# A change to a kernel

A Trainium2 kernel in raw Bass. Each change is traced through the code before it is run; then its result is given, and at the end why.

## The inputs

From the reference program:

~~~python
D_MODEL = 2048
BATCH = 1
SEQ = 256
DEPTH = 1
DEC_BATCH = 8
DEC_SEQ = 4
PAST_LEN = 2048
PAGE_SIZE = 128
A_HEADS = 8
A_DK = 128
A_DV = 128
A_KEY_WIDTH = A_HEADS * A_DK
A_WIDTH = A_HEADS * A_DV
HGRN_CHUNK = 64
B_HEADS = 16
B_KV_HEADS = 4
B_GROUP = B_HEADS // B_KV_HEADS
B_HD = 64
B_WIDTH = B_HEADS * B_HD
B_KV_WIDTH = B_KV_HEADS * B_HD
WINDOW = 128
ATTN_SCALE = 1.0 / math.sqrt(B_HD)
NEG_LOGIT = -1e30
LB_FLOOR = 1e-20
N_BUCKETS = 32
MAX_DISTANCE = 128
MIX_WIDTH = A_WIDTH + B_WIDTH
SPLIT_POINTS = (A_KEY_WIDTH,
                2 * A_KEY_WIDTH,
                2 * A_KEY_WIDTH + A_WIDTH,
                2 * A_KEY_WIDTH + 2 * A_WIDTH,
                2 * A_KEY_WIDTH + 2 * A_WIDTH + B_WIDTH,
                2 * A_KEY_WIDTH + 2 * A_WIDTH + B_WIDTH + B_KV_WIDTH)
IN_WIDTH = 2 * A_KEY_WIDTH + 2 * A_WIDTH + B_WIDTH + 2 * B_KV_WIDTH
D_FF = ((8 * D_MODEL // 3 + 255) // 256) * 256
RMS_EPS = 1e-6
_drawn_inputs = setup_inputs
def setup_inputs(seed: int = 0) -> dict:
    key = jax.random.key(seed)
    ks = jax.random.split(key, 20)
    w = min(WINDOW, PAST_LEN)
    def nrm(k, shape, scale):
        return scale * jax.random.normal(k, shape, jnp.float32)
    return {
        'x_prompt': nrm(ks[0], (BATCH, SEQ, D_MODEL), 1.0),
        'x_sample': nrm(ks[1], (DEC_BATCH, DEC_SEQ, D_MODEL), 1.0),
        'cache_k': nrm(ks[2], (DEPTH, DEC_BATCH, w, B_KV_HEADS, B_HD), 1.0),
        'cache_v': nrm(ks[3], (DEPTH, DEC_BATCH, w, B_KV_HEADS, B_HD), 1.0),
        'state_hgrn': nrm(ks[4], (DEPTH, DEC_BATCH, A_HEADS, A_DK, A_DV), 0.5),
        'norm_mix': 1.0 + nrm(ks[5], (DEPTH, D_MODEL), 0.02),
        'w_in': nrm(ks[6], (DEPTH, D_MODEL, IN_WIDTH), D_MODEL ** -0.5),
        'lower_bounds': 1.0 + nrm(ks[7], (DEPTH, A_KEY_WIDTH), 0.1),
        'hgrn_norm': 1.0 + nrm(ks[8], (DEPTH, A_DV), 0.02),
        'q_norm': 1.0 + nrm(ks[9], (DEPTH, B_HD), 0.02),
        'k_norm': 1.0 + nrm(ks[10], (DEPTH, B_HD), 0.02),
        'attn_sinks': nrm(ks[11], (DEPTH, B_HEADS), 0.5),
        'rel_bias_table': nrm(ks[12], (N_BUCKETS, B_HEADS), 0.5),
        'w_out': nrm(ks[13], (DEPTH, MIX_WIDTH, D_MODEL), MIX_WIDTH ** -0.5),
        'norm_ffn': 1.0 + nrm(ks[14], (DEPTH, D_MODEL), 0.02),
        'w_gate': nrm(ks[15], (DEPTH, D_MODEL, D_FF), D_MODEL ** -0.5),
        'w_up': nrm(ks[16], (DEPTH, D_MODEL, D_FF), D_MODEL ** -0.5),
        'w_down': nrm(ks[17], (DEPTH, D_FF, D_MODEL), D_FF ** -0.5),
    }
def setup_inputs(seed=0):
    import zlib
    import numpy as np
    out = dict(_drawn_inputs(seed))
    spreads = {}
    factors = {'hgrn_norm': 6.212, 'q_norm': 26.227, 'attn_sinks': 82.73, 'norm_ffn': 4.018}
    for name, (base, spread) in spreads.items():
        noise = np.random.default_rng([zlib.crc32(name.encode()), seed]).standard_normal(out[name].shape)
        drawn = base * np.exp(spread * noise) if base else spread * noise
        out[name] = __import__('jax').numpy.asarray(drawn.astype(out[name].dtype))
    for name, factor in factors.items():
        out[name] = (out[name] * factor).astype(out[name].dtype)
    return out
~~~

## The kernel

This version passes the check below. Parts that the changes do not touch are left out, as marked.

~~~python
import math
from contextlib import ExitStack
import numpy as np
import concourse.bass as bass
from concourse import mybir
F32 = mybir.dt.float32
F32R = mybir.dt.float32r
U8 = mybir.dt.uint8
ALU = mybir.AluOpType
ACT = mybir.ActivationFunctionType
AX = mybir.AxisListType
P = 128
D = 2048
KD = D // P
TP = 256
NB, LB = 8, 4
TS = NB * LB
T = TP + TS
NTT = 3
AH = 8
BH, KVH, G, HD = 16, 4, 4, 64
WIN = 128
# ... lines 23 to 33 left out
FC = 4
# ... lines 35 to 47 left out
S_LV = 29
# ... lines 49 to 57 left out
LEVELS = [0, 1, 2, 4, 8, 16, 32, 64]
NG, HG = 2, 4
# ... lines 60 to 67 left out
def constants():
# ... lines 69 to 73 left out
    own = np.zeros((P, NB), np.float32)
# ... lines 75 to 89 left out
def layer_kernel(nc, x_prompt, x_sample, cache_k, cache_v, state_hgrn, norm_mix, w_in, lower_bounds, hgrn_norm,
# ... lines 91 to 101 left out
    with ExitStack() as ctx:
# ... lines 103 to 114 left out
        reg_qkf = sb("reg_qkf", [P, 3 * 8 * T])
        reg_g = sb("reg_g", [P, 8, T])
        reg_v = sb("reg_v", [P, 3072])
        reg_a = sb("reg_a", [P, 3072])
        reg_t = sb("reg_t", [P, 2016])
# ... lines 120 to 131 left out
        own = small[:, 256:264]
        xT = reg_x[:, :].rearrange("p (k t) -> p k t", k=KD)
        xtok = reg_qkf[:, 0:NTT * D].rearrange("p (j d) -> p j d", j=NTT)
        q_a = reg_qkf[:, 0:8 * T].rearrange("p (h t) -> p h t", h=AH)
        k_a = reg_qkf[:, 8 * T:16 * T].rearrange("p (h t) -> p h t", h=AH)
        f_a = reg_qkf[:, 16 * T:24 * T].rearrange("p (h t) -> p h t", h=AH)
# ... lines 138 to 148 left out
        NK = WIN + TS
# ... lines 150 to 174 left out
        a_cross = reg_a[:, 2048:3072].rearrange("p (h t) -> p h t", h=AH)
# ... lines 176 to 188 left out
        acc = [ctx.enter_context(nc.psum_tensor(f"acc{i}", [P, 512], F32)) for i in range(4)]
        mx = ctx.enter_context(nc.psum_tensor("mx", [P, 4, 512], F32))
        x_slot = [mx[:, i, 0:T] for i in range(4)] + [acc[1][:, 0:T], acc[2][:, 0:T]]
        sp_bank = [mx[:, 2, 0:256], mx[:, 3, 0:256], acc[2][:, 0:256], acc[3][:, 0:256]]
        x_in = [[sem(f"x_in{j}_{half}") for half in range(2 if j < 2 else 1)] for j in range(NTT)]
# ... lines 194 to 197 left out
        masks_in = sem("masks_in")
# ... lines 199 to 283 left out
        lv_done = sem("lv_done")
        lv_kept = sem("lv_kept")
        lv_next = sem("lv_next")
        at_zero = sem("at_zero")
# ... lines 288 to 366 left out
        def _(sp):
            sp.dma_start(small[:, :], c_small).then_inc(small_in, 16)
            for half in range(2):
                cols = slice(1024 * half, 1024 * half + 1024)
                for j in range(2):
                    sp.dma_start(xtok[:, j, cols], x_prompt[0, P * j:P * j + P, cols]).then_inc(x_in[j][half], 16)
                if half == 0:
                    sp.dma_start(xtok[0:TS, 2, :], x_sample.rearrange("b l d -> (b l) d")).then_inc(x_in[2][0], 16)
# ... lines 375 to 381 left out
            for s in range(S_O, S_FFN):
                half, m = divmod(s - S_O, 8)
# ... lines 384 to 395 left out
            def store_y(cols):
                for j in range(2):
                    sp.dma_start(y_prompt[0, P * j:P * j + P, cols], xtok[:, j, cols]).then_inc(y_out, 16)
                sp.dma_start(y_sample.rearrange("b l d -> (b l) d")[:, cols], xtok[0:TS, 2, cols]).then_inc(y_out, 16)
# ... lines 400 to 409 left out
        def _(pool):
# ... lines 411 to 419 left out
            pool.dma_start(masks[:, :], c_masks).then_inc(masks_in, 16)
            pool.wait_ge(ones_set, 1)
            nc.gpsimd.memset(table[32:33, :], NEG).then_inc(at_zero, 1)
            pool.wait_ge(at_zero, 1)
# ... lines 424 to 451 left out
            for n in range(2 * KVH):
# ... lines 453 to 455 left out
                cols = slice(0, 2 * WIN) if j else slice(WIN, 2 * WIN)
                width = 2 * WIN if j else WIN
                sc = scores[:, n % 2, :, cols]
                nc.gpsimd.tensor_tensor(sc, sc, st[:, n % 2, 4, :].unsqueeze(2).broadcast_to([P, G, width]),
                                        ALU.mult).then_inc(sc_probs, 1)
# ... lines 461 to 483 left out
            nc.gpsimd.memset(reg_a[:, :], 0.0).then_inc(at_zero, 1)
            nc.gpsimd.memset(a_s, 0.0).then_inc(at_zero, 1)
# ... lines 486 to 491 left out
            def store_state(u):
                pool.wait_ge(s0_new, HG * u + HG)
# ... lines 494 to 520 left out
            pool.wait_ge(ps_out, 16 * AH // 2)
# ... lines 522 to 534 left out
        def _(act):
# ... lines 536 to 569 left out
            def evacuate(s):
# ... lines 571 to 577 left out
                elif s < S_Q:
# ... lines 579 to 581 left out
                    nc.scalar.activation(f_a[:, h, :], f_a[:, h, :], ACT.Sigmoid).then_inc(f_sig, 1)
                elif s < S_I:
                    h = s - S_Q
                    act.wait_ge(z_made, AH + h + 1)
                    if h >= 2:
                        act.wait_ge(q_made, h - 1)
                    nc.scalar.activation(sig[:, h % 2, :], q_a[:, h, :], ACT.Sigmoid).then_inc(q_sig, 1)
                elif s < S_G:
# ... lines 590 to 595 left out
                    nc.scalar.activation(iT[:, h % 2, 0:TP], acc[bank_in(s)][:, 0:TP], ACT.Copy).then_inc(i_copied, 1)
                elif s < S_O:
                    h = s - S_G
                    act.wait_ge(z_made, 2 * AH + h + 1)
# ... lines 600 to 609 left out
            def token_major():
# ... lines 611 to 616 left out
                nc.scalar.activation(v_tok[0:TS, 2, :], mx[0:TS, 1, 0:256], ACT.Copy).then_inc(vk_tok, 1)
                nc.scalar.activation(k_tok[0:TS, 1, :], mx[0:TS, 1, 256:512], ACT.Copy).then_inc(vk_tok, 1)
            def exps(n):
                j = n % 2
                cols = slice(0, 2 * WIN) if j else slice(WIN, 2 * WIN)
# ... lines 622 to 642 left out
            def q_to_rows():
# ... lines 644 to 651 left out
                for n in range(2):
                    nc.scalar.activation(kT_cache[:, n, :, WIN:NK], kvT[:, 0:2, TP:T], ACT.Copy).then_inc(kn_copied, 1)
# ... lines 654 to 670 left out
            def s_out_copy():
# ... lines 672 to 677 left out
                nc.scalar.activation(mix_h[:, :, TP:T], s_out, ACT.Copy).then_inc(so_copied, 1)
# ... lines 679 to 689 left out
            def sampled_out_copy(g):
                act.wait_ge(o_t, g + 1)
                nc.scalar.activation(q_a[:, HG * g:HG * g + HG, TP:T],
                                     sp_bank[3][:, P:2 * P].rearrange("p (h t) -> p h t", h=HG), ACT.Copy).then_inc(sm_oc, 1)
            def prompt_out_copy(h):
                act.wait_ge(po_done, h + 1)
                nc.scalar.activation(q_a[:, h, 0:TP], mx[:, h % 2, 0:TP], ACT.Copy).then_inc(po_copied, 1)
# ... lines 697 to 705 left out
            def h_squares(heads):
                act.wait_ge(g_made, AH)
                act.wait_ge(po_copied, AH)
                act.wait_ge(sm_oc, NG)
                for h in heads:
                    if h >= 4:
                        act.wait_ge(h_ssq, 1)
                    nc.scalar.activation(h_sqs[:, h % 4, :], q_a[:, h, :], ACT.Square).then_inc(h_sq, 1)
            def h_high(heads):
                act.wait_ge(unit_done, S_O)
                for h in heads:
                    act.wait_ge(h_gated, h + 1)
                    nc.scalar.activation(act_h[:, h, :], q_a[:, h, :], ACT.Copy).then_inc(hh_done, 1)
# ... lines 719 to 727 left out
            for row, gain in ((R_Q, q_norm), (R_K, k_norm)):
                act.dma_start(param_rows[row:row + 1].rearrange("o (n d) -> o n d", n=2),
                              gain.unsqueeze(1).broadcast_to([1, 2, HD])).then_inc(params_in, 16)
# ... lines 731 to 835 left out
            nc.scalar.activation(xtok[0:TS, 2, 1536:1920], mx[0:TS, 2, 0:384], ACT.Copy).then_inc(yt_copied_a, 1)
# ... lines 837 to 840 left out
        def _(dve):
# ... lines 842 to 852 left out
            def mean_square(rows, ps, width, n):
                nc.vector.tensor_scalar(rows, ps, 1.0 / width, EPS, ALU.mult, ALU.add).then_inc(ms_done, 1)
# ... lines 855 to 904 left out
            def evacuate(s):
                ps = acc[bank_in(s)][:, 0:T]
# ... lines 907 to 919 left out
                nc.vector.tensor_tensor(dst, ps, rstd1[:, :], ALU.mult).then_inc(qkv_done if s < S_F else z_made, 1)
            def finish(s):
# ... lines 922 to 928 left out
                elif S_Q <= s < S_I:
                    h = s - S_Q
                    dve.wait_ge(q_sig, h + 1)
                    nc.vector.tensor_tensor(q_a[:, h, :], q_a[:, h, :], sig[:, h % 2, :], ALU.mult).then_inc(q_made, 1)
                elif S_G <= s < S_O:
                    h = s - S_G
                    dve.wait_ge(g_sig, h + 1)
                    nc.vector.tensor_tensor(reg_g[:, h, :], reg_g[:, h, :], sig[:, h % 2, :], ALU.mult)\
# ... lines 937 to 941 left out
            def qk_norm(turns):
                for n in turns:
# ... lines 944 to 947 left out
                    nc.vector.scalar_tensor_tensor(out=dst, in0=dst, scalar=g, in1=mx[:, n % 4, 0:T],
                                                   op0=ALU.mult, op1=ALU.mult).then_inc(qk_normed, 1)
            def softmax_front(n):
                k, j = divmod(n, 2)
                cols = slice(0, 2 * WIN) if j else slice(WIN, 2 * WIN)
                width = 2 * WIN if j else WIN
                sc = scores[:, n % 2, :, cols]
# ... lines 955 to 959 left out
                ps = mx[:, 0:2, :].rearrange("p a (b s) -> p (a b) s", b=2)[:, :, 0:width]
                nc.vector.tensor_tensor(sc, ps, bias_buf[k % 2][:, :, cols], ALU.add).then_inc(sc_biased, 1)
# ... lines 962 to 969 left out
                nc.vector.tensor_scalar(mneg, st[:, n % 2, 0, :], -1.0, None, ALU.mult).then_inc(sc_max, 1)
# ... lines 971 to 974 left out
            def out_low(n):
                k, j = divmod(n, 2)
# ... lines 977 to 994 left out
            def s_bias_add(n):
# ... lines 996 to 1000 left out
                ps = mx[:, n, 0:3 * NK].rearrange("p (b s) -> p b s", b=3)[:, 0:nb, :]
                nc.vector.tensor_tensor(s_scores[:, b0:b0 + nb, 0:WIN], ps[:, :, 0:WIN],
                                        s_bias[:, 0:WIN].unsqueeze(1).broadcast_to([P, nb, WIN]), ALU.add)
                nc.vector.tensor_tensor(s_scores[:, b0:b0 + nb, WIN:NK], ps[:, :, WIN:NK],
                                        s_bias_new[:, b0:b0 + nb, :], ALU.add).then_inc(ss_biased, 1)
            def s_softmax_front():
# ... lines 1007 to 1009 left out
                nc.vector.tensor_scalar(s_st[:, 1, :], s_st[:, 0, :], -1.0, None, ALU.mult)
                nc.vector.tensor_scalar(s_st[:, 2, :], s_st[:, 0, :], -1.0, head_g[:, 3:4], ALU.mult, ALU.add)\
                    .then_inc(ss_max, 1)
            def s_softmax_back():
# ... lines 1014 to 1016 left out
                nc.vector.tensor_tensor(s_scores, s_scores, s_st[:, 4, :].unsqueeze(2).broadcast_to([P, NB, NK]),
                                        ALU.mult).then_inc(ss_probs, 1)
            def s_out_copy():
                dve.wait_ge(so_t, 2)
                for g in range(G):
                    ins = nc.vector.tensor_copy(s_out_to(g, 1), s_out_from(g, 1))
                ins.then_inc(so_copied_v, 1)
            def s_out_low():
# ... lines 1025 to 1035 stand in the diff
                    else:
                        own, ps, keep = own.unsqueeze(2), ps.unsqueeze(2), keep.unsqueeze(2)
# ... lines 1038 to 1086 stand in the diff
                g, p = divmod(u, 4)
                dve.wait_ge(sm_o, u + 1)
                for bb in range(2):
                    ps = sp_bank[1][:, P * bb:P * bb + P]
                    mine = own[:, 2 * p + bb:2 * p + bb + 1]
                    if p == 0 and bb == 0:
                        if g:
                            dve.wait_ge(o_t, g)
                        link(nc.vector.tensor_scalar(o_tok, ps, mine, None, ALU.mult))
                    else:
                        ins = nc.vector.scalar_tensor_tensor(out=o_tok, in0=ps, scalar=mine, in1=o_tok, op0=ALU.mult,
# ... lines 1098 to 1106 left out
            def new_states(u):
                g, p = divmod(u, 4)
                dve.wait_ge(s0_in[u % 4], 32 * (u // 4 + 1))
                dve.wait_ge(sm_st, u + 1)
                for hh in range(HG):
                    for bb in range(2):
                        t = TP + LB * (2 * p + bb)
                        s = s0[:, u % 4, hh, bb, :]
                        ins = nc.vector.scalar_tensor_tensor(
                            out=s, in0=s, scalar=f_a[:, HG * g + hh, t:t + 1],
                            in1=sp_bank[hh][:, P * bb:P * bb + P], op0=ALU.mult, op1=ALU.add)
                    ins.then_inc(s0_new, 1)
            def h_norm_rows():
                dve.wait_ge(h_ssq, 2)
                dve.wait_ge(ps_done, AH // 2)
                mean_square(h_rows, mx[:, 0, 0:T], P, 3)
                nc.vector.reciprocal(h_rows, h_rows).then_inc(h_rowsd, 1)
            def h_out(heads):
                def gate(h):
                    dve.wait_ge(h_normed, h + 1)
                    nc.vector.tensor_tensor(q_a[:, h, :], q_a[:, h, :], reg_g[:, h, :], ALU.mult).then_inc(h_gated, 1)
                def lows(h):
                    dve.wait_ge(hh_done, h + 1)
                    nc.vector.tensor_tensor(act_l[:, h, :], q_a[:, h, :], act_h[:, h, :].bitcast(F32),
                                            ALU.subtract).then_inc(hl_done, 1)
                for h in heads:
                    dve.wait_ge(h_bc, h + 1)
                    nc.vector.scalar_tensor_tensor(out=q_a[:, h, :], in0=q_a[:, h, :], scalar=head_g[:, 2:3],
                                                   in1=mx[:, h % 4, 0:T], op0=ALU.mult, op1=ALU.mult)\
                        .then_inc(h_normed, 1)
                    gate(h)
                for h in heads:
# ... lines 1139 to 1148 left out
            def x2_low(m):
                dve.wait_ge(xgh_done, m + 1)
                nc.vector.scalar_tensor_tensor(out=act_l[:, x2_place(m), :], in0=xT[:, m, :],
                                               scalar=gains[:, 1, m:m + 1],
                                               in1=act_h[:, x2_place(m), :].bitcast(F32),
                                               op0=ALU.mult, op1=ALU.subtract).then_inc(xgl_done, 1)
            norm1()
            for s in range(S_FFN):
# ... lines 1157 to 1184 left out
                if s == S_SA + 2:
                    s_bias_add(1)
                    s_bias_add(2)
                    s_softmax_front()
                    s_softmax_back()
                if s == S_SA + 5:
                    s_out_copy()
# ... lines 1192 to 1209 stand in the diff
                    h_out(range(4 * (s - S_HN - 2), 4 * (s - S_HN - 1)))
                if S_AT <= s + 1 < S_AT + 8:
                    continue
                if s < S_O:
                    evacuate(s)
                if S_O <= s:
                    for u in (2 * (s - S_O), 2 * (s - S_O) + 1):
# ... lines 1217 to 1220 left out
                if not (S_SM <= s < S_SM + NU or s == S_FFN - 1):
                    if s and not S_LV - 1 <= s < S_SM:
# ... lines 1223 to 1231 left out
            def gate_up(c):
                for i in range(GU):
                    t, up = divmod(i, 2)
                    n = c * FC + t
                    ps = acc[bank_gu(i)][:, 0:T]
                    dve.wait_ge(unit_done, units_ffn(c, i, False))
                    if not up:
                        if n >= 2:
                            dve.wait_ge(gate_silu, n - 1)
                        nc.vector.tensor_tensor(tmp[:, t % 2, :], ps, rstd2, ALU.mult).then_inc(gate_scaled, 1)
                        dve.wait_ge(gate_silu, n + 1)
                        nc.vector.tensor_tensor(tmp[:, 2 + t % 2, :], tmp[:, 2 + t % 2, :], rstd2, ALU.mult)\
                            .then_inc(gate_ready, 1)
                    else:
# ... lines 1246 to 1248 left out
                        nc.vector.tensor_tensor(tmp[:, 4 + t % 2, :], ps, tmp[:, 2 + t % 2, :], ALU.mult)\
# ... lines 1250 to 1279 left out
            nc.vector.tensor_copy(xtok[0:TS, 2, 1920:2048], acc[0][0:TS, 0:P]).then_inc(yt_copied_v, 1)
        @block.tensor
        def _(pe):
            mm = nc.tensor.matmul
            def x_transpose(k):
# ... lines 1285 to 1287 left out
                for j in range(NTT):
                    rows = P if j < 2 else TS
# ... lines 1290 to 1294 left out
            def spread_rms():
                for j in range(NTT):
                    rows = P if j < 2 else TS
                    pe.wait_ge(diag_made, j + 1)
                    ins = mm(mx[:, 3, P * j:P * j + rows], ones, rms_diag[:, j, 0:rows], start=True, stop=True)
# ... lines 1300 to 1314 left out
            def bias_by_distance():
                pe.wait_ge(early_in, 64)
                pe.wait_ge(at_zero, 1)
                mm(mx[0:BH, 3, 0:384], table[:, :], bucket_of, start=True, stop=True).then_inc(lut_done, 1)
# ... lines 1319 to 1338 left out
            def passes_as_they_come(bank, s, high_sem, low_sem, between, place=lambda i: i):
# ... lines 1340 to 1352 left out
            def passes_by_halves(bank, s, high_sem, low_sem, place):
# ... lines 1354 to 1386 left out
            def token_major():
# ... lines 1388 to 1394 left out
                for c in range(2):
                    nc.tensor.transpose(mx[0:TS, 1, P * c:P * c + P], kvT[:, 2 + c, TP:T], ident)
                    nc.tensor.transpose(mx[0:TS, 1, 256 + P * c:256 + P * c + P], kvT[:, c, TP:T], ident)
                    ins = nc.tensor.transpose(mx[:, 2, P * c:P * c + P], kvT[:, c, P:TP], ident)
                ins.then_inc(vk_t, 1)
            def prompt_scores(n):
                k, j = divmod(n, 2)
                width = 2 * WIN if j else WIN
# ... lines 1403 to 1408 left out
                for g in range(G):
                    par, gg = g % 2, g // 2
                    half = slice(HD * par, HD * par + HD)
                    ins = mm(mx[:, par, 256 * gg:256 * gg + width], reg_g[half, 2 * k + gg, P * j:P * j + P],
                             k_both[half, k, 0:width], start=True, stop=True)
# ... lines 1414 to 1428 left out
            def prompt_out(n):
                k, j = divmod(n, 2)
# ... lines 1431 to 1433 left out
                for g in range(G):
                    par, gg = g % 2, g // 2
                    for blk in range(1 - j, 2):
                        ins = mm(mx[HD * par:HD * par + HD, 2, P * gg:P * gg + P],
# ... lines 1438 to 1440 left out
            def sampled_scores(i):
# ... lines 1442 to 1446 left out
                else:
                    pe.wait_ge(kc_copied, i)
                    for b in (2 * i - 2, 2 * i - 1):
                        for k in range(KVH):
                            ins = mm(mx[32 * k:32 * k + 32, b // 3, NK * (b % 3):NK * (b % 3) + NK],
# ... lines 1452 to 1460 left out
            def sampled_probs():
                pe.wait_ge(ss_probs, 1)
                for n in range(2):
                    for b in range(4 * n, 4 * n + 4):
                        nc.tensor.transpose(mx[:, 2 * n, P * (b % 4):P * (b % 4) + P], s_scores[:, b, 0:WIN], ident)
                        ins = nc.tensor.transpose(mx[0:TS, 2 * n + 1, P * (b % 4):P * (b % 4) + P],
                                                  s_scores[:, b, WIN:NK], ident)
                    ins.then_inc(sp_t, 1)
            def sampled_out():
# ... lines 1470 to 1472 left out
                for b in range(NB):
                    for k in range(KVH):
                        mm(out[32 * k:32 * k + 32, b], s_probs_t[:, b, 32 * k:32 * k + 32],
                           v_cache[:, b, HD * k:HD * k + HD], start=True, stop=False)
                    for k in range(KVH):
                        ins = mm(out[32 * k:32 * k + 32, b], s_new_t[:, b, 32 * k:32 * k + 32],
                                 v_tok[0:TS, 2, HD * k:HD * k + HD], start=False, stop=True)
                ins.then_inc(so_done, 1)
            def sampled_out_turned():
                pe.wait_ge(so_tok, 1)
                pe.wait_ge(z_made, AH + 28 - S_Q)
                for b in range(NB):
                    ins = nc.tensor.transpose(acc[2 + b // 4][0:HD, P * (b % 4):P * (b % 4) + P],
# ... lines 1486 to 1507 stand in the diff
                            at = P * j + span * c
                            q = q_a[:, h, at:at + span]
                            if lv:
# ... lines 1511 to 1537 stand in the diff
                    pe.wait_ge(s0_new, HG * min(u, NU - 1) + bank + 1)
            def v_transpose(h):
                states_taken(S_VT + h, 0)
# ... lines 1541 to 1546 stand in the diff
            def sampled_keys(g):
                states_taken(S_SM + 4 * g, 2)
                pe.wait_ge(so_copied, 1)
                pe.wait_ge(so_copied_v, 1)
                pe.wait_ge(is_made, HG * g + HG)
                for hh in range(HG):
                    mm(sp_bank[2][TS * hh:TS * hh + TS, 0:P], k_a[:, HG * g + hh, TP:T], ident, start=True, stop=True)
                nc.tensor.transpose(sp_bank[2][:, P:2 * P], reg_v[:, 2048 + P * g:2048 + P * g + P], ident).then_inc(kv_t, 1)
            def sampled_heads(u):
                g, p = divmod(u, 4)
                states_taken(S_SM + u, 1)
                if u == 0:
                    pe.wait_ge(lv_kept, lv_units_through(2))
# ... lines 1560 to 1562 left out
                for hh in range(HG):
                    ins = mm(sp_bank[1][TS * hh:TS * hh + TS], q_a[:, HG * g + hh, TP:T],
                             s0[:, u % 4, hh].rearrange("p b v -> p (b v)"), start=True, stop=True)
                ins.then_inc(sm_o, 1)
                if p == 1:
                    states_taken(S_SM + u, 3)
                    pe.wait_ge(kv_copied, g + 1)
                    mm(sp_bank[3][:, 0:P], a_s[:, g, :], vt_s, start=True, stop=True).then_inc(sm_own, 1)
# ... lines 1571 to 1574 left out
            def sampled_states(u):
                g, p = divmod(u, 4)
                pe.wait_ge(v_tokd, min(S_SM + u - S_VT + 1, AH))
# ... lines 1578 to 1581 left out
                elif g:
                    pe.wait_ge(sm_oc, g)
                pe.wait_ge(v_owned, u + 1)
                for hh in range(HG):
                    rows = slice(TS * hh, TS * hh + TS)
                    ins = mm(sp_bank[hh], kt_s[rows, :],
                             v_own[rows, u % 2].rearrange("p b v -> p (b v)"), start=True, stop=True)
                ins.then_inc(sm_st, 1)
            def prompt_head(h):
                if h < 2:
                    pe.wait_ge(lv_kept, lv_units_through(7) + 2)
                    pe.wait_ge(v_tokd, AH)
                else:
                    pe.wait_ge(po_copied, h - 1)
                mm(mx[:, h % 2, 0:P], v_a[:, 0, P * h:P * h + P], a_own[:, h, 0, :], start=True, stop=True)
                mm(mx[:, h % 2, P:TP], v_a[:, 0, P * h:P * h + P], a_cross[:, h, :], start=True, stop=False)
                mm(mx[:, h % 2, P:TP], v_a[:, 1, P * h:P * h + P], a_own[:, h, 1, :], start=False, stop=True)\
# ... lines 1599 to 1605 stand in the diff
                    pe.wait_ge(ps_copied, i)
                for h in (2 * i, 2 * i + 1):
                    for j in range(2):
                        ins = nc.tensor.transpose(mx[:, 2, 256 * (h % 2) + P * j:256 * (h % 2) + P * j + P],
                                                  k_a[:, h, P * j:P * j + P], ident)
                ins.then_inc(ktp_done, 1)
            def prompt_states(i):
                pe.wait_ge(ktp_copied, i + 1)
                for h in (2 * i, 2 * i + 1):
                    for j in range(2):
                        ins = mm(mx[:, 3, P * (h % 2):P * (h % 2) + P], kt_p[:, h % 2, j, :],
                                 v_a[:, j, P * h:P * h + P], start=(j == 0), stop=(j == 1))
                ins.then_inc(ps_done, 1)
            def h_squares(b):
                pe.wait_ge(po_copied, AH)
                pe.wait_ge(h_sq, 4 * b + 4)
                for g in range(4):
                    ins = mm(mx[32 * g:32 * g + 32, 0, 0:T], whole_win[:, 32 - 2 * b:64 - 2 * b], h_sqs[:, g, :],
                             start=(b == 0), stop=(b == 1))
                ins.then_inc(h_ssq, 1)
            def h_broadcast(b):
                pe.wait_ge(h_rowsd, 1)
                pe.wait_ge(ps_copied, AH // 2)
                for g in range(4):
                    rows = slice(32 * g, 32 * g + 32)
                    if b:
                        pe.wait_ge(h_normed, g + 1)
                    mm(mx[:, g, 0:T], ident[rows, 32 * g + 2 * b:32 * g + 2 * b + 1].broadcast_to([32, P]), h_rows[rows],
                       start=True, stop=True).then_inc(h_bc, 1)
            def x2_ssq():
                pe.wait_ge(sq2_done, 2 * KD - 1)
                pe.wait_ge(ones_set, 2)
                mm(mx[:, 0, 0:T], ones2, tmp[:, 0, :], start=True, stop=True).then_inc(ssq2_done, 1)
            def at_start(s):
# ... lines 1640 to 1646 left out
                    prompt_scores(s - S_AT)
                if 0 <= s - S_AT - 2 < 8:
                    prompt_out(s - S_AT - 2)
                if S_SA <= s <= S_SA + 2:
                    sampled_scores(2 * (s - S_SA))
                if s == S_SA + 4:
                    sampled_probs()
# ... lines 1654 to 1662 stand in the diff
                    prompt_head(2 * (s - S_PO))
                    prompt_head(2 * (s - S_PO) + 1)
                if 0 <= s - S_PS < 4:
                    prompt_keys(s - S_PS)
                if s == S_HN:
                    h_squares(0)
# ... lines 1669 to 1674 stand in the diff
                    qk_squares(s // 8)
                if s == S_QKN - 2:
                    qk_squares(2)
                if s == S_QKN - 1:
                    qk_broadcast(range(0, 4))
                if s == S_QKN:
                    qk_broadcast(range(8, 10))
# ... lines 1682 to 1687 left out
                if 0 <= s - S_VT < AH:
# ... lines 1689 to 1701 left out
            def unit_free(u):
# ... lines 1703 to 1709 left out
                elif p < S_F:
                    pe.wait_ge(qkv_done, p + 1)
                elif p < S_Q:
                    pe.wait_ge(z_made, p - S_F + 1)
                elif p < S_I:
                    pe.wait_ge(z_made, AH + p - S_Q + 1)
                elif p < S_G:
                    pe.wait_ge(i_copied, p - S_I + 1)
                elif p < S_O:
                    pe.wait_ge(z_made, 2 * AH + p - S_G + 1)
                elif p < U_FFN:
                    pe.wait_ge(x_added, p - U_O + 1)
            for s in range(S_FFN):
# ... lines 1723 to 1727 left out
                if s < S_O:
# ... lines 1729 to 1734 left out
                    else:
                        passes(bank_in(s), s, KD, slice(0, P), act_h, act_l, between)
                else:
# ... lines 1738 to 1740 left out
                    if s == S_O2:
                        pe.wait_ge(hl_done, AH)
                    for n in range(2):
# ... lines 1744 to 1746 left out
                        passes(u % 4, s, 8, slice(P * n, P * n + P), a_hi, a_lo,
# ... lines 1748 to 1750 left out
            def gate_up(c):
                for i in range(GU):
                    t, up = divmod(i, 2)
                    bank = bank_gu(i)
# ... lines 1755 to 1757 left out
                    elif c == 0:
                        pe.wait_ge(x_added, 29 + i)
                    elif c == 1:
# ... lines 1761 to 1768 left out
                    if first:
                        passes_by_halves(bank, gu_slab(c), xgh_done, xgl_done, x2_place)
                        x2_ssq()
                    else:
                        passes(bank, gu_slab(c) + i, KD, slice(0, P), act_h, act_l, between, x2_place)
            def y_group(q):
# ... lines 1775 to 1778 left out
                for j in range(NTT):
                    rows = P if j < 2 else TS
# ... lines 1781 to 1784 left out
            def y_unit(i):
# ... lines 1786 to 1789 left out
                for j in range(NTT):
                    rows = P if j < 2 else TS
                    if i < 3:
                        out = mx[0:rows, j, P * i:P * i + P]
                    elif j < 2:
                        out = mx[:, 3, P * j:P * j + P]
                    else:
                        out = acc[0][0:TS, 0:P]
# ... lines 1798 to 1800 left out
            def down(c):
                half = FC * (c % 2)
                pe.wait_ge(innerl_done, FC * c + FC)
                for i in range(DN):
                    s = dn_slab(c) + i
                    pe.wait_ge(high_done, s + 1)
                    for n in range(4):
# ... lines 1808 to 1810 left out
                        elif c == NCH - 1:
# ... lines 1812 to 1820 left out
                        passes(n, dn_slab(c) + i, FC, slice(P * n, P * n + P), mix_h[:, half:half + FC, :],
                               mix_l[:, half:half + FC, :], between)
# ... lines 1823 to 1828 left out
def bank_in(s):
    return s % 2 if S_TWO <= s < S_O else s % 4
def user_ahead(u):
    return u - 2 if S_TWO + 2 <= u < S_O + 2 else u - 4
def right_halves(a, n):
    return a.rearrange("p (b two n) -> p b two n", two=2, n=n)[:, :, 1, :]
def blocks_of(a, n):
# ... lines 1836 to 1843 stand in the diff
        'q_norm', 'k_norm', 'attn_sinks', 'rel_bias_table', 'w_out', 'norm_ffn', 'w_gate', 'w_up', 'w_down']
_OUTS = [(1, TP, D), (NB, LB, D), (1, 1, WIN, KVH, HD), (1, 1, WIN, KVH, HD), (1, 1, AH, P, P),
         (1, NB, WIN, KVH, HD), (1, NB, WIN, KVH, HD), (1, NB, AH, P, P)]
def kernel(**inputs):
    import numpy as _np
    import concourse.bacc as _bacc
    from concourse import mybir as _mybir
# ... lines 1851 to 1865 left out
~~~

## The check

Each version is built for the chip and then run in the instruction-level simulator with its race detector on. The run must end, and the outputs must be finite and agree with the reference within bounds. A version can fail by a data race, a semaphore race, a deadlock, NaN or inf, wrong values, a read of memory that it has not written, or a refusal by the build. The simulator fills memory that was never written with NaN and refuses most reads of bytes that still belong to an earlier tile.

## Change 1, to the kernel above

~~~diff
--- before.py
+++ after.py
@@ -1025,11 +1025,11 @@
                 dve.wait_ge(so_copied, 2)
                 nc.vector.tensor_tensor(mix_l[:, :, TP:T], s_out, mix_h[:, :, TP:T].bitcast(F32), ALU.subtract)\
                     .then_inc(mixl_done, 1)
-            def level_merge(lv):
+            def level_merge(lv, half):
                 mask = masks[:, P * lv:P * lv + P]
-                def merge(own, ps, blocks, unit):
-                    dve.wait_ge(lv_done, unit + 1)
-                    keep = mask
+                def merge(own, bank, cols, blocks, i):
+                    ps, keep = mx[:, lv_bank(lv, half, i), cols], mask
+                    dve.wait_ge(lv_done, lv_unit(lv, half, i) + 1)
                     if lv:
                         own, keep = right_halves(own, LEVELS[lv]), right_halves(keep, LEVELS[lv])
                         ps = blocks_of(ps, LEVELS[lv])
@@ -1038,49 +1038,53 @@
                     own, ps = (a.rearrange("p (m b) n -> p m b n", m=blocks) for a in (own, ps))
                     nc.vector.copy_predicated(own, keep.unsqueeze(1).broadcast_to(list(own.shape)), ps)\
                         .then_inc(lv_kept, 1)
+                sampled = reg_t[:, 1152 + P * half:1152 + P * half + P]
                 if lv == 0:
-                    dve.wait_ge(at_zero, 3)
-                    dve.wait_ge(masks_in, 16)
-                    for b in range(4):
-                        merge(reg_a[:, 512 * b:512 * b + 512], mx[:, b, :], 4, lv_unit(0, b))
-                    merge(reg_t[:, 1152:1408], mx[:, 0, 0:256], NG, lv_unit(0, 4))
+                    if half == 0:
+                        dve.wait_ge(at_zero, 3)
+                        dve.wait_ge(masks_in, 16)
+                    for i in range(2):
+                        at = 1024 * half + 512 * i
+                        merge(reg_a[:, at:at + 512], i, slice(0, 512), 4, i)
+                    merge(sampled, 2, slice(P * half, P * half + P), 1, 2)
                     return
-                dve.wait_ge(lv_kept, lv_units_through(lv - 1))
-                for b in range(2):
-                    merge(reg_a[:, 1024 * b:1024 * b + 1024], mx[:, b, :], 8, lv_unit(lv, b))
+                dve.wait_ge(lv_kept, lv_unit(lv - 1, half + 1))
+                merge(reg_a[:, 1024 * half:1024 * half + 1024], 0, slice(0, 512), 8, 0)
                 if lv < 3:
-                    merge(reg_t[:, 1152:1408], mx[:, 3, 0:128], NG, lv_unit(lv, 2))
-            def level_up(lv):
+                    merge(sampled, 2, slice(64 * half, 64 * half + 64), 1, 2)
+            def level_up(lv, half):
                 n = LEVELS[lv]
+                heads = slice(4 * half, 4 * half + 4)
                 if lv == 0:
-                    nc.vector.tensor_tensor(reg_qkf[:, 0:8 * T], reg_qkf[:, 0:8 * T], reg_qkf[:, 16 * T:24 * T],
-                                            ALU.mult).then_inc(lv_next, 1)
+                    nc.vector.tensor_tensor(q_a[:, heads, :], q_a[:, heads, :], f_a[:, heads, :], ALU.mult)\
+                        .then_inc(lv_next, 1)
                     return
                 width = T if n < LB else TP
                 def blocks(a):
-                    return a[:, :, 0:width].rearrange("p h (b two n) -> p h b two n", two=2, n=n)
+                    return a[:, heads, 0:width].rearrange("p h (b two n) -> p h b two n", two=2, n=n)
                 nblk = width // (2 * n)
                 fl, fr = blocks(f_a)[:, :, :, 0, 0:1], blocks(f_a)[:, :, :, 1, 0:1]
                 q_r, k_l = blocks(q_a)[:, :, :, 1, :], blocks(k_a)[:, :, :, 0, :]
                 if n == 1:
                     fb, fa = fl, fr
                 else:
-                    fb, fa = fl.broadcast_to([P, AH, nblk, n]), fr.broadcast_to([P, AH, nblk, n])
+                    fb, fa = fl.broadcast_to([P, 4, nblk, n]), fr.broadcast_to([P, 4, nblk, n])
                 nc.vector.tensor_tensor(q_r, q_r, fb, ALU.mult)
                 nc.vector.tensor_tensor(k_l, k_l, fa, ALU.mult).then_inc(lv_next, 1)
-                dve.wait_ge(lv_next, lv + 1)
+                dve.wait_ge(lv_next, 2 * lv + half + 1)
                 link(nc.vector.tensor_tensor(fl, fl, fr, ALU.mult))
-            def next_level(lv):
-                dve.wait_ge(lv_done, lv_units_through(lv))
+            def next_level(lv, half):
+                dve.wait_ge(lv_done, lv_unit(lv, half + 1))
                 if lv:
-                    dve.wait_ge(lv_next, lv)
-                level_up(lv)
-            def cross_copy():
-                for b in range(2):
-                    dve.wait_ge(lv_done, lv_units_through(7) + b + 1)
-                    nc.vector.tensor_copy(a_cross[:, 4 * b:4 * b + 4, :],
-                                          mx[:, b, :].rearrange("p (h t) -> p h t", h=4)).then_inc(lv_kept, 1)
-                dve.wait_ge(lv_next, 8)
+                    dve.wait_ge(lv_next, 2 * (lv - 1) + half + 1)
+                level_up(lv, half)
+            def cross_copy(half):
+                dve.wait_ge(lv_done, lv_unit(8, half) + 1)
+                nc.vector.tensor_copy(a_cross[:, 4 * half:4 * half + 4, :],
+                                      mx[:, half, :].rearrange("p (h t) -> p h t", h=4)).then_inc(lv_kept, 1)
+                if half == 0:
+                    return
+                dve.wait_ge(lv_next, 16)
                 nc.vector.tensor_tensor(k_a[:, :, 0:P], k_a[:, :, 0:P], f_a[:, :, P:P + 1].broadcast_to([P, AH, P]),
                                         ALU.mult).then_inc(lv_next, 1)
             def sampled_take(u):
@@ -1192,18 +1196,22 @@
                 if s == S_SA + 6:
                     s_out_low()
                 if 0 <= s - S_LV < 8:
-                    level_merge(s - S_LV)
+                    level_merge(s - S_LV, 0)
+                    next_level(s - S_LV, 0)
                 if 0 <= s - S_SM - 1 < NU:
                     new_states(s - S_SM - 1)
                     finish(s - 1)
-                if 0 <= s - S_LV < 8:
-                    next_level(s - S_LV)
                 if S_LV <= s <= S_SM + NU:
                     low(s - 1 + WL, units_through(s - 1))
                 if s == S_LV + 8:
-                    cross_copy()
+                    cross_copy(0)
                 if 0 <= s - S_SM < NU:
                     sampled_take(s - S_SM)
+                if 0 <= s - S_LV < 8:
+                    level_merge(s - S_LV, 1)
+                    next_level(s - S_LV, 1)
+                if s == S_LV + 8:
+                    cross_copy(1)
                 if s == S_HN + 1:
                     h_norm_rows()
                 if s in (S_HN + 2, S_HN + 3):
@@ -1486,22 +1494,24 @@
                                               s_tok[:, HD * b:HD * b + HD], ident)
                     if b % 4 == 3:
                         ins.then_inc(so_t, 1)
-            def level(lv):
+            def level(lv, half):
                 w = P // 2 if lv else P
                 if lv:
-                    pe.wait_ge(lv_next, lv)
-                else:
+                    pe.wait_ge(lv_next, 2 * (lv - 1) + half + 1)
+                elif half == 0:
                     pe.wait_ge(q_made, AH)
                     pe.wait_ge(k_made, AH)
                     pe.wait_ge(so_tok, 1)
-                if lv == 1:
-                    pe.wait_ge(lv_kept, lv_units_through(0))
+                if lv == 1 and half:
+                    pe.wait_ge(lv_kept, lv_unit(0, 1, 2) + 1)
+                elif lv:
+                    pe.wait_ge(lv_kept, lv_unit(lv - 1, half) + 1)
                 per = 8 if lv else 4
-                for b in range(16 // per):
-                    if lv > 1:
-                        pe.wait_ge(lv_kept, lv_unit(lv - 1, b) + 1)
+                for b in range(8 // per):
+                    if (lv, half, b) == (0, 1, 1):
+                        pe.wait_ge(lv_kept, lv_unit(0, 0, 2) + 1)
                     for i in range(per):
-                        h, j = divmod(per * b + i, 2)
+                        h, j = divmod(8 * half + per * b + i, 2)
                         n = LEVELS[lv]
                         span = max(2 * n, 32)
                         for c in range(P // span):
@@ -1511,27 +1521,31 @@
                                 q = right_halves(q, n)
                             keys = n if n >= 16 else span
                             wide = w * span // P
-                            ins = mm(mx[span * c:span * c + keys, b, w * i + wide * c:w * i + wide * c + wide],
+                            ins = mm(mx[span * c:span * c + keys, lv_bank(lv, half, b),
+                                        w * i + wide * c:w * i + wide * c + wide],
                                      k_a[:, h, at:at + keys], q, start=True, stop=True)
                     ins.then_inc(lv_done, 1)
                 if lv < 3:
-                    pe.wait_ge(lv_kept, lv_units_through(lv - 1) if lv else 1)
-                    for g in range(NG):
-                        q = q_a[:, HG * g:HG * g + HG, TP:T]
-                        out = mx[:, 3 if lv else 0, w * g:w * g + w]
-                        if lv:
-                            q = q.rearrange("p h (b two n) -> p h b two n", two=2, n=LEVELS[lv])[:, :, :, 1, :]
-                        for hh in range(HG):
-                            ins = mm(out[TS * hh:TS * hh + TS], k_a[:, HG * g + hh, TP:T], q, start=True, stop=True)
+                    if lv == 0 and half:
+                        pe.wait_ge(lv_kept, lv_unit(0, 0, 1) + 1)
+                    elif lv == 1:
+                        pe.wait_ge(lv_kept, lv_unit(0, 1) + 1)
+                    elif lv:
+                        pe.wait_ge(lv_kept, lv_unit(lv - 1, half + 1))
+                    q = q_a[:, HG * half:HG * half + HG, TP:T]
+                    out = mx[:, lv_bank(lv, half, 2), w * half:w * half + w]
+                    if lv:
+                        q = q.rearrange("p h (b two n) -> p h b two n", two=2, n=LEVELS[lv])[:, :, :, 1, :]
+                    for hh in range(HG):
+                        ins = mm(out[TS * hh:TS * hh + TS], k_a[:, HG * half + hh, TP:T], q, start=True, stop=True)
                     ins.then_inc(lv_done, 1)
-            def cross():
-                pe.wait_ge(lv_next, 8)
-                for b in range(2):
-                    pe.wait_ge(lv_kept, lv_unit(7, b) + 1)
-                    for i in range(4):
-                        h = 4 * b + i
-                        ins = mm(mx[:, b, P * i:P * i + P], k_a[:, h, 0:P], q_a[:, h, P:TP], start=True, stop=True)
-                    ins.then_inc(lv_done, 1)
+            def cross(half):
+                pe.wait_ge(lv_next, 14 + half + 1)
+                pe.wait_ge(lv_kept, lv_unit(7, half) + 1)
+                for i in range(4):
+                    h = 4 * half + i
+                    ins = mm(mx[:, half, P * i:P * i + P], k_a[:, h, 0:P], q_a[:, h, P:TP], start=True, stop=True)
+                ins.then_inc(lv_done, 1)
             def states_taken(s, bank):
                 u = s - S_SM - 1
                 if u >= 0:
@@ -1541,6 +1555,8 @@
                 pe.wait_ge(i_copied, h + 1)
                 if h:
                     pe.wait_ge(v_tokd, h)
+                else:
+                    pe.wait_ge(lv_kept, lv_unit(0, 1, 1) + 1)
                 for j in range(2):
                     ins = nc.tensor.transpose(sp_bank[0][:, P * j:P * j + P], iT[:, h % 2, P * j:P * j + P], ident)
                 ins.then_inc(v_t, 1)
@@ -1599,7 +1615,7 @@
                     .then_inc(po_done, 1)
             def prompt_keys(i):
                 if i == 0:
-                    pe.wait_ge(lv_next, 9)
+                    pe.wait_ge(lv_next, 17)
                     pe.wait_ge(s0_new, HG * NU)
                     pe.wait_ge(sm_oc, NG)
                 else:
@@ -1654,9 +1670,9 @@
                 if s == S_SA + 5:
                     sampled_out_turned()
                 if 0 <= s - S_LV < 8:
-                    level(s - S_LV)
+                    level(s - S_LV, 0)
                 if s == S_LV + 8:
-                    cross()
+                    cross(0)
                 if 0 <= s - S_SM - 1 < NU:
                     sampled_states(s - S_SM - 1)
                 if 0 <= s - S_PO < 4:
@@ -1669,6 +1685,10 @@
                 if s == S_QKN:
                     qk_broadcast(range(4, 8))
             def in_the_middle(s):
+                if 0 <= s - S_LV < 8:
+                    level(s - S_LV, 1)
+                if s == S_LV + 8:
+                    cross(1)
                 if s == 2:
                     spread_rms()
                 if s in (5, 9):
@@ -1836,8 +1856,12 @@
     return a.rearrange("p (b n) -> p b n", n=n)
 def x2_place(m):
     return (m + 8) % KD
-def lv_unit(lv, b):
-    return (0, 5, 8, 11, 13, 15, 17, 19, 21)[lv] + b
+def lv_unit(lv, half, i=0):
+    return (0, 6, 10, 14, 16, 18, 20, 22, 24)[lv] + half * (3, 2, 2, 1, 1, 1, 1, 1, 1)[lv] + min(i, 1 if 0 < lv < 3 else i)
+def lv_bank(lv, half, i):
+    if lv:
+        return 3 if i == 2 else half
+    return ((0, 1, 2), (3, 2, 1))[half][i]
 def lv_units_through(lv):
     return lv_unit(lv + 1, 0)
 _INS = ['x_prompt', 'x_sample', 'cache_k', 'cache_v', 'state_hgrn', 'norm_mix', 'w_in', 'lower_bounds', 'hgrn_norm',
~~~

### Trace

**1. Hunks.**
- DVE `level_merge(lv, half)`: splits `reg_a` (1024 columns per half) and the sampled part of `reg_t` (128 columns per half). It takes its bank from `lv_bank` and its count from `lv_unit`.
- `level_up`, `next_level`: four heads each of `q_a`, `k_a`, `f_a`. `lv_next` now has two increments per level.
- `cross_copy(half)`: one `mx` bank. The last `lv_next` increment becomes 17.
- DVE schedule: half 0 comes early in step s, half 1 after `low` and `sampled_take`.
- PE `level(lv, half)` and `cross(half)`: half 0 in `at_start`, half 1 at the head of `in_the_middle`.
- `v_transpose(0)` gets a wait on `lv_kept`; `prompt_keys` waits for 17.
- Helpers: new `lv_unit`, `lv_bank`.

**2. Unit numbers.** Level 0 gives half 0 units 0, 1, 2 and half 1 units 3, 4, 5. Level 1 gives 6, 7 and 8, 9, because `min(i, 1)` maps i = 2 to 1. Level 2 gives 10, 11 and 12, 13. Level 3 gives 14 and 15, level 7 gives 22 and 23, and the cross gives 24 and 25. `lv_unit(lv, 2)` equals the next base: 0+6, 6+4, 10+4, 14+2. PE issues in this order and DVE merges in this order, so both counts match. `lv_units_through(7) + 2` = 26 is the whole total.

**3. `lv_next`.** Level lv, half h raises it to 2·lv+h+1. PE `level(1,0)` waits for 1, `level(1,1)` for 2 and `level(7,1)` for 14. `cross(0)` and `cross(1)` wait for 15 and 16. `cross_copy(1)` waits for 16 and raises it to 17, which is what `prompt_keys(0)` waits for. These agree.

**4. Does an update overwrite operands PE still reads?** `level_up(lv, 0)` writes heads 0 to 3. `next_level` first waits `lv_done >= lv_unit(lv, half + 1)`, so for lv = 1, half 0 it waits for 8, which covers units 6 and 7. PE's half 1 reads heads 4 to 7 only. `cross_copy(1)` rewrites all of `k_a[:, :, 0:P]`, but `lv_done >= 26` puts both cross units first. In `level_up`, the `fl` write follows `dve.wait_ge(lv_next, 2 * lv + half + 1)`, which fires on the `k_l` product. The body of `link` is left out.

**5. Merge accumulators on DVE.** The Trainium skill on VectorE says its own drain does not make a read-after-write safe. The wait `lv_kept >= lv_unit(lv - 1, half + 1)` gives 3 for (1,0), 6 for (1,1) and 10 for (2,1). Each covers the earlier merge of that half, sampled part included. Shapes for sampled, lv = 1: `own` is 128 columns, right halves [P,64,1]; `ps` is 64 columns, [P,64,1]; m = 1. For lv = 0 both are [P,128,1]. The `bank` argument of `merge` is unused and harmless.

**6. Level 0 banks.** Half 0 uses banks 0, 1, 2 and half 1 uses 3, 2, 1. (0,1,b=1) writes bank 2 after `lv_kept >= 3`, so unit 2 has been read. Sampled half 1 writes bank 1 columns 128:256 after `lv_kept >= 2`, with 3 already met. `v_transpose(0)` writes `sp_bank[0]`, bank 2, and waits for 5, so unit 4 has been read. Level 0 closes.

**7. Level 1, scores.** (1,0) writes bank 0 after `lv_kept >= 1`. (1,1) writes bank 1 after `lv_kept >= lv_unit(0, 1, 2) + 1` = 6, so unit 5 has been read. From level 2 on, half h writes bank h after `lv_unit(lv - 1, h) + 1`, the previous reader of that bank. Good.

**8. Level 1, sampled part in bank 3.** (1,0) writes bank 3 columns 0:64 after `lv_kept >= 4`, so unit 3 has been read. (1,1) writes bank 3 columns 64:128. Its waits are `lv_next >= 2`, `lv_kept >= 6`, then `elif lv == 1: pe.wait_ge(lv_kept, lv_unit(0, 1) + 1)` = 4. Who may be reading bank 3 then? Unit 7, `merge(sampled, 2, slice(64 * half, ...), 1, 2)` with half 0, reads `mx[:, 3, 0:64]` and completes as `lv_kept` = 8. None of the three waits reaches 8. `lv_next` = 2 comes from `level_up(0,1)`, in the DVE step before. DVE may therefore be inside merge 7 while PE writes bank 3, all four quadrants.

**9. Are the bytes different, and does that matter?** The columns are disjoint. The skill page on PSUM says two engines on the same bank and quadrant collide whatever the address, and asks for semaphore guards by bank. Disjoint columns therefore do not close this.

**10. Same place at level 2.** `level(2,0)` writes bank 3 columns 0:64 after `lv_next >= 3`, `lv_kept >= 7` and `lv_kept >= lv_unit(1, 1)` = 8. Unit 9, `mx[:, 3, 64:128]`, is kept at 10. The third `lv_next` increment comes from `level_up(1,0)`, which DVE issues before merge 9. `level(2,1)` waits for `lv_kept >= 10`, while unit 11 is kept at 12. Three pairs are unguarded. The removed code waited for `lv_units_through(lv - 1)`, with one sampled unit per level, so it never had such a pair.

**11. Could other waits order them?** Between `level(1,0)` and `level(1,1)` PE runs part of unit 30's passes. `unit_free` for this range waits on `i_copied` or earlier counts, an ACT increment for the i units. The waits on weight lows follow DVE `low(s - 1 + WL, ...)`. WL and the body of `passes` are left out. With a ring of two or more slabs, low(30) is issued at step 29 or earlier, before merge 7. No printed line orders the pair; only elapsed time separates them.

**12. Deadlock.** At step 29 DVE does merge (0,0), update, `low`, merge (0,1). PE's `level(0,1)` needs 3, available from the first merge. `v_transpose` needs 5, and PE has already issued units 3 and 4 because `level` heads `in_the_middle`. At later steps `level(lv, 1)` needs only products of the step before, and `sampled_take` precedes merge half 1 with no reverse wait printed. No cycle appears.

**13. Later users.** `sampled_heads(0)` writes bank 3 after `lv_kept >= 14`, past unit 13. `cross(h)` writes bank h after 23 or 24. `prompt_head` waits for 26. `a_cross` starts at column 2048, above the half 1 merge range 1024:2048. All closed.

**14. Weighing.** Counts, shapes, operand ranges and data values hold. What remains is bank 3 at levels 1 and 2, where PE writes one half's columns while DVE may read the other half's, with no semaphore between. Bytes never overlap, so a check by bytes alone would let it through. A check by bank would report a PSUM conflict, first at unit 9's write against unit 7's merge. The forecast is a bank conflict, with some doubt over timing and the hidden waits.

Verdict before the run: it fails with a data race (chance of passing: 36 in 100).

### Result

The version failed with a data race.

~~~text
PsumBankConflict: PSUM bank conflict (core 0): PE WRITE(mx) and the earlier DVE READ(mx) both use PSUM bank 7, partitions 0-31, and nothing orders them: the earlier instruction is DVE instruction #247 and engine PE is only synchronized with DVE instructions through #243.
Prior Instruction I-2493 : DVE CopyPredicated wait:S[lv_done]>=8 out=[dt.float32@reg_t_set+1153:[[2016, 128], [2, 64]]] in=[dt.uint8@masks_set+129:[[1024, 128], [2, 64]], dt.float32@mx_set+1536:[[2048, 128], [1, 64]]]  update:S[lv_kept]++1
Current Instruction I-6709 :  PE Matmult wait:S[lv_kept]>=4 out=[dt.float32@mx_set+1600:[[2048, 32], [1, 64]]] in=[dt.float32@reg_qkf_set+1409:[[6912, 128], [288, 4], [2, 16]], dt.float32@reg_qkf_set+3712:[[6912, 128], [1, 32]]] start_tensor_calc=True stop_tensor_calc=True tile_size=(128, 32) tile_position=(0, 0) 
~~~

## Trying a fix

Step 8 found this pair, and step 10 its two level 2 relatives. The DVE read at `mx_set+1536`, waiting for `lv_done` 8, is unit 7; the PE write at `mx_set+1600`, waiting for `lv_kept` 4, is unit 9. Each bank 3 write needs the preceding sampled merge counted.

~~~diff
--- before.py
+++ after.py
@@ -1529,8 +1529,8 @@
                     if lv == 0 and half:
                         pe.wait_ge(lv_kept, lv_unit(0, 0, 1) + 1)
-                    elif lv == 1:
+                    elif lv == 1 and half == 0:
                         pe.wait_ge(lv_kept, lv_unit(0, 1) + 1)
                     elif lv:
-                        pe.wait_ge(lv_kept, lv_unit(lv - 1, half + 1))
+                        pe.wait_ge(lv_kept, lv_unit(lv, half))
                     q = q_a[:, HG * half:HG * half + HG, TP:T]
                     out = mx[:, lv_bank(lv, half, 2), w * half:w * half + w]
~~~

The waits become 8 for `level(1, 1)`, 10 for `level(2, 0)` and 12 for `level(2, 1)`, past units 7, 9 and 11. `level(1, 0)` keeps 4, enough for unit 3. The new risk is a deadlock, but each awaited merge needs only products PE issued earlier, and the printed DVE order reaches it first. Left-out waits, or a later fault hidden by this one, leave some doubt. Chance of passing: 87 in 100.

The patched version passed the check.

The patched version passed the check and was not run on a chip. The patch cures the fault. It gives up the overlap of half 1's and level 2's sampled matmuls with the preceding merge in bank 3, and the matmuls behind them in PE's program order wait too. "Each bank 3 write needs the preceding sampled merge counted" is too wide: `level(1, 0)` needs unit 3, a score merge, as the forecast says. The level 2 waits were not tested alone.

## Why change 1 failed

The deciding rule is in the Trainium skill's page on PSUM: guard by bank and quadrant, not by address. That page measured such collisions on trn2, with wrong reads and an error status, so an overlap would harm a chip run. Whether these two overlap in time there was not tried. In the original kernel the sampled unit of level 1 or 2 waited for `lv_units_through(lv - 1)`, which counts every merge of the levels before.

The trace in hindsight. Steps 8 and 9 decided it, and both hold. Step 11 rested on left-out lines: which `unit_free` branch applies and the value of WL were guesses. The result settles that doubt, since PE is synchronized with DVE only through #243. Step 10's two level 2 pairs recount correctly (8 against 10, 10 against 12). The failing run names neither of them, and the patched version guards both. Step 14 named the first pair correctly.

To carry over. When one unit of PSUM work is split into halves that share a bank and a quadrant in disjoint columns, check that each half's TensorE write is ordered after the other half's last earlier VectorE read there, for instance by comparing its wait value with that read's own count.
